# A change to a kernel

A Trainium2 kernel in raw Bass. Each change is traced through the code before it is run; then its result is given, and at the end why.

## The inputs

From the reference program:

~~~python
D_MODEL = 1024
BATCH = 1
SEQ = 512
DEPTH = 1
DEC_BATCH = 1
DEC_SEQ = 256
PAST_LEN = 128
MIX_W = D_MODEL
ATT_W = MIX_W // 2
ATT_HEADS = 4
ATT_V_DIM = ATT_W // ATT_HEADS
ATT_QK_DIM = ATT_V_DIM // 2
ROT_DIM = ATT_QK_DIM // 4
ROPE_THETA = 500000.0
Q_BLOCK = 128
M_W = MIX_W - ATT_W
M_HEADS = 4
M_HEAD_DIM = M_W // M_HEADS
M_CHUNK = 128
CONV_K = 5
N_GATES = 4 * M_HEADS
SPLITS = (ATT_W, ATT_W, ATT_W, M_W, M_W, M_W, M_W, N_GATES)
PROJ_W = sum(SPLITS)
SPLIT_AT = tuple(sum(SPLITS[:j + 1]) for j in range(len(SPLITS) - 1))
PEER_HEADS = 8
PEER_QDIM = 256
PEER_HALF = PEER_QDIM // 2
N_KEYS = 128
N_EXPERTS = N_KEYS * N_KEYS
PEER_TOPK = 16
PEER_BLOCK = 128
PLE_DIM = 256
EPS = 1e-6
kernel_name = "hymba_diffattn_mlstm_peer_encoder"
_drawn_inputs = setup_inputs
def setup_inputs(seed: int = 0) -> dict:
    key = jax.random.key(seed)
    ks = jax.random.split(key, 24)
    f32 = jnp.float32
    nrm = lambda k, shape, scale: jax.random.normal(k, shape, f32) * scale
    gain = lambda k, shape: 1.0 + 0.02 * jax.random.normal(k, shape, f32)
    f_bias = jnp.linspace(3.0, 6.0, M_HEADS, dtype=f32)
    zb = jnp.zeros((M_HEADS,), f32)
    gate_off = jnp.stack([zb, f_bias, zb, f_bias])
    gate_bias = (0.1 * jax.random.normal(ks[6], (DEPTH, 4, M_HEADS), f32) + gate_off).reshape(DEPTH, N_GATES)
    return {
        "x_prompt": nrm(ks[0], (BATCH, SEQ, D_MODEL), 1.0),
        "x_sample": nrm(ks[1], (DEC_BATCH, DEC_SEQ, D_MODEL), 1.0),
        "p_prompt": nrm(ks[2], (DEPTH, BATCH, SEQ, PLE_DIM), 1.0),
        "p_sample": nrm(ks[3], (DEPTH, DEC_BATCH, DEC_SEQ, PLE_DIM), 1.0),
        "norm_mix": gain(ks[4], (DEPTH, D_MODEL)),
        "w_in": nrm(ks[5], (DEPTH, D_MODEL, PROJ_W), D_MODEL ** -0.5),
        "gate_bias": gate_bias,
        "conv_qk": nrm(ks[7], (DEPTH, CONV_K, 2 * M_W), CONV_K ** -0.5),
        "lambda_qk": nrm(ks[8], (DEPTH, 4, ATT_QK_DIM), 0.1),
        "attn_gain": gain(ks[9], (DEPTH, ATT_V_DIM)),
        "mlstm_gain": gain(ks[10], (DEPTH, M_W)),
        "w_out": nrm(ks[11], (DEPTH, MIX_W, D_MODEL), MIX_W ** -0.5),
        "norm_ffn": gain(ks[12], (DEPTH, D_MODEL)),
        "peer_wq": nrm(ks[13], (DEPTH, D_MODEL, PEER_HEADS * PEER_QDIM), D_MODEL ** -0.5),
        "peer_subkeys": nrm(ks[14], (DEPTH, PEER_HEADS, 2, N_KEYS, PEER_HALF), PEER_HALF ** -0.5),
        "peer_u": nrm(ks[15], (DEPTH, N_EXPERTS, D_MODEL), D_MODEL ** -0.5),
        "peer_v": nrm(ks[16], (DEPTH, N_EXPERTS, D_MODEL), PEER_HEADS ** -0.5),
        "norm_ple": gain(ks[17], (DEPTH, D_MODEL)),
        "ple_w_gate": nrm(ks[18], (DEPTH, D_MODEL, D_MODEL), D_MODEL ** -0.5),
        "ple_w_proj": nrm(ks[19], (DEPTH, PLE_DIM, D_MODEL), PLE_DIM ** -0.5),
        "norm_final": gain(ks[20], (D_MODEL,)),
    }
def setup_inputs(seed=0):
    import zlib
    import numpy as np
    out = dict(_drawn_inputs(seed))
    spreads = {}
    factors = {'attn_gain': 9.719,
     'mlstm_gain': 8.529,
     'norm_ffn': 9.068,
     'norm_ple': 64.0,
     'norm_final': 8.674}
    for name, (base, spread) in spreads.items():
        noise = np.random.default_rng([zlib.crc32(name.encode()), seed]).standard_normal(out[name].shape)
        drawn = base * np.exp(spread * noise) if base else spread * noise
        out[name] = __import__('jax').numpy.asarray(drawn.astype(out[name].dtype))
    for name, factor in factors.items():
        out[name] = (out[name] * factor).astype(out[name].dtype)
    return out
~~~

## The kernel

This version passes the check below. Parts that the changes do not touch are left out, as marked.

~~~python
from contextlib import ExitStack
import concourse.bass as bass
from concourse import mybir
ALU = mybir.AluOpType
ACT = mybir.ActivationFunctionType
AX = mybir.AxisListType
F32 = mybir.dt.float32
U32 = mybir.dt.uint32
BF16 = mybir.dt.bfloat16
P = 128
D = 1024
DC = D // P
NT = 6
TOK = NT * P
H = 4
HALF = 8
QK = 64
PH = 8
K16 = 16
NSLOT = PH * K16
# ... lines 21 to 24 left out
NK = 128
# ... lines 26 to 37 left out
NGRP = NK // GRP
NS = 2
URING = 3
BLOCKS = [("mq", 1536), ("mk", 2048), ("mv", 2560), ("mo", 3072), ("aq", 0), ("ak", 512), ("av", 1024)]
GATE0 = 3584
# ... lines 43 to 50 stand in the diff
        "comb_done": 8, "cnorm": 4, "ctrans": 4, "cat_hi": 4, "bc_done": 4, "num_used": 8,
         "cvar": 2, "crstd": 2, "pads_made": 3}
def norms_before(k, event):
    earlier = NORMS[:NORMS.index(k)]
    tiles = sum(NORM_TILES[e] for e in earlier)
    return {"ssq": tiles, "var": tiles, "rstd": tiles, "hn": tiles, "trans": 2 * tiles, "hi": 2 * tiles, "hT": 2 * tiles}[event]
# ... lines 57 to 76 left out
DOTS = [("dot", r // P, r % P) for r in range(NS * NSLOT)]
# ... lines 78 to 81 left out
def plan_mixing():
# ... lines 83 to 93 left out
        if g < TILES["A"]:
            at["cat", g] = take(dots, 4 if g < 2 else 0)
        at["out", g] = take(dots, (2, 2, 2, 2, 4, 4, 2, 0)[g])
    for q in range(2 * PH):
        at["wq", q] = take(second, 2) + take(dots, 2 if q < 15 else 0)
    return at, dots
def dots_at(plan, points):
    return sum(1 for p in points for step in plan[p] if step[0] == "dot")
def row_places(early, wide):
    last, uses, out = [-1] * 6, [0] * 6, []
    for r in range(2 * NS * NSLOT):
        b = min(range(3 if r < early else 6 if r < wide else 4), key=lambda n: last[n])
        uses[b] += 1
        out.append((b, last[b] + 1, uses[b]))
        last[b] = r
    return out
FIRST = 14
TILE_SLOTS = 27
def unit_slot(u):
    t, j = divmod(u, P // TU)
    return FIRST + TILE_SLOTS * t + TILE_SLOTS * j // (P // TU)
def plan_up(dots):
    at = [[] for _ in range(NK + 1)]
    sparse = dots[:]
    row = [("row", r // P, r % P) for r in range(NS * NSLOT)]
    cut = sum(1 for d in dots if d[1] == 0)
# ... lines 120 to 138 left out
    for n in range(FIRST + ND * TILE_SLOTS, NK - 1):
        at[n] += take(sparse, 3)
    return at, sparse
MIX_PLAN, LEFT = plan_mixing()
EARLY = dots_at(MIX_PLAN, [("slot", i) for i in range(3 * TILES["A"])])
LATER = [("att", m) for m in range(H * TILES["A"])] + [("cat", t) for t in range(TILES["A"])] + [("out", g) for g in range(2 * TILES["A"])]
# ... lines 145 to 151 stand in the diff
LEFT = LEFT[:len(LEFT) - TAIL_ROWS]
DOWN_PLAN = [LEFT[len(LEFT) * n // (NK - 2):len(LEFT) * (n + 1) // (NK - 2)] for n in range(NK - 2)] + [[], []]
def hymba_layer(nc, x_a, x_b, pT_a, pT_b, norm_mix, w_in, gate_w, gate_b, conv_w, lambda_qk, attn_gain,
                mlstm_gain, w_out, norm_ffn, peer_wq, subkeysT, uT, peer_u, peer_v, norm_ple,
                ple_w_gate, ple_w_proj, norm_final, rope, y_a, y_b):
    ctx = ExitStack()
    with ctx:
        def sb(name, shape, dt=F32):
            return ctx.enter_context(nc.sbuf_tensor(name, shape, dt))
# ... lines 161 to 164 left out
        def view(at, *dims):
            n = 1
            for d in dims:
                n *= d
            assert at + n <= WORDS, (at, dims)
            v = arena[:, at:at + n]
            if len(dims) == 2:
                return v.rearrange("p (a b) -> p a b", a=dims[0])
            if len(dims) == 3:
                return v.rearrange("p (a b c) -> p a b c", a=dims[0], b=dims[1])
            return v
# ... lines 176 to 182 left out
        X_AT, HT_AT, W_AT = 0, NT * D, NT * D + 4096
# ... lines 184 to 188 left out
        WS_AT = AV_AT + 2048
        WBC_AT = WS_AT + 4096
        SEL_AT = WBC_AT + 1024
        NOW_AT = SEL_AT + 1024
# ... lines 193 to 196 left out
        X = view(X_AT, NT, D)
        W = view(W_AT, 2, DC, 512)
        Ws = [halves(W_AT + b * 4096, 4096, 2, DC, 512) for b in range(2)]
# ... lines 200 to 203 left out
        hT = {"B": halves(NOW_AT, 2 * P * DC, 2, DC, 2 * P), "A": halves(HT_AT, 4 * P * DC, 2, DC, 4 * P)}
# ... lines 205 to 216 left out
        hn = view(WS_AT, 2, D)
# ... lines 218 to 231 left out
        xn = view(XN_AT, NS, D)
        norm_out = {"mixB": hn, "mixA": hn, "ffnB": xn, "ffnA": hn}
# ... lines 234 to 238 left out
        found = halves(CAND_AT, NSLOT * K16 // 2, NSLOT // 2, K16, 2)
        u_rows = [view(ROW_AT + i * D, D) for i in range(URING)]
        u_rows += [view(SEL_AT, D), view(VM_AT, D), view(VM_AT + D, D)]
        xs = halves(PRE_AT, 4096, 2, DC, DTOK)
        xh, xl = xs[:, 0], xs[:, 1]
        hF = {"B": hT["B"], "A": xs}
        uf = view(MT_AT, 4, DC * NK)
        UB_AT = VM_AT
        uh = [halves(UB_AT + i * 1024, 512, DC, NK) for i in range(4)]
        ul = [halves(UB_AT + i * 1024 + 512, 512, DC, NK) for i in range(4)]
# ... lines 249 to 251 left out
        gst = [view(W_AT + i * NK * PART, NK, PART) for i in range(2)]
        gst_a = view(WS_AT + 2048, 2, DTOK)
        gf = [view(HT_AT + i * GRP * DTOK, PARTS, GRP * PART) for i in range(2)]
        vbf = [arena[:, at:at + GRP * D].bitcast(BF16).rearrange("p (a k n) -> p a k n", a=2, k=GRP)
               for at in (UB_AT, PRE_AT)]
        vf = [view(at, GRP, D) for at in (AV_AT, MT_AT)]
        af = [view(at, GRP, DTOK) for at in (NOW_AT, CAND_AT)]
        abf = [arena[:, at:at + GRP * DTOK].bitcast(BF16).rearrange("p (a k n) -> p a k n", a=2, k=GRP)
               for at in (XN_AT, WS_AT + 2048 + 1024)]
# ... lines 261 to 266 stand in the diff
        yt = view(UB_AT, 4, D)
        pT = view(NOW_AT, 2, TOK)
        wp = view(NOW_AT + 2 * TOK, 2, D)
        sig = view(AV_AT, 2, 512)
        plp = view(AV_AT + 1024, 2, 512)
        assert NOW_AT + 2 * TOK + 2 * D <= XN_AT
        small = sb("small", [P, 1024])
        spos = [0]
        def tiny(*dims, dt=F32):
# ... lines 276 to 285 left out
            elif len(dims) == 3:
# ... lines 287 to 296 left out
        ssq = tiny(NT)
        var = tiny(NT)
        rstd = tiny(NT)
# ... lines 300 to 354 left out
        ps = ctx.enter_context(nc.psum_tensor("ps", [P, 8, 512], F32))
        x_ready = [sem(f"x_ready{t}") for t in range(NT)]
# ... lines 357 to 363 left out
        N = {e: sem(f"norm_{e}") for e in ("ssq", "var", "rstd", "hn", "trans", "hi", "hT")}
# ... lines 365 to 380 left out
        row_used = sem("row_used")
# ... lines 382 to 393 left out
        weighed, ah_done, act_done, dn_done = sem("weighed"), sem("ah_done"), sem("act_done"), sem("dn_done")
        x_done = sem("x_done")
        ple_ready = sem("ple_ready")
        pg_done, pg_sig, pp_used = sem("pg_done"), sem("pg_sig"), sem("pp_used")
        y_ready, y_out = sem("y_ready"), [sem("y_out0"), sem("y_out1")]
# ... lines 399 to 437 left out
        def _(sp):
# ... lines 439 to 452 left out
            def load_x(t):
                sp.dma_start(X[:, t], x_rows(t)).then_inc(x_ready[t], 16)
# ... lines 455 to 474 left out
            sp.wait_ge(N["hn"], norms_before("mixA", "hn") + 4)
            sp.dma_start(lq, lambda_qk.rearrange("(o a) b -> o a b", o=1).to_broadcast([P, 4, QK])).then_inc(lam_ready, 16)
            for s in ORDER:
                nt = TILES[s]
                first = w_index(s, 0)
# ... lines 480 to 487 left out
                else:
                    for i in range(2):
                        sp.wait_ge(w_stored[i], 16 * ((PER_SEQ + 3 - i) // 2))
# ... lines 491 to 538 left out
            sp.wait_ge(best_ready, NT)
# ... lines 540 to 548 left out
            sp.wait_ge(u_split, NK)
            load_v(2)
            load_v(3)
            for n in (2 * PER_SEQ, 2 * PER_SEQ + 1):
                load_block(n)
            for i in range(2):
                sp.wait_ge(ga_out[i], 16 * NK // 2)
# ... lines 556 to 559 left out
                load_v(2 * g + 1)
                load_a(2 * g + 1)
            sp.dma_start(wbc2, row_of(norm_ple)).then_inc(wbc_ready, 16)
            sp.wait_ge(act_done, NK)
            sp.dma_start(pT[:, :, 0:512], pT_a.rearrange("(c p) n -> p c n", p=P)).then_inc(ple_ready, 16)
# ... lines 565 to 575 stand in the diff
        def _(pool):
            g = nc.gpsimd
            g.memset(ident[:], 0.0).then_inc(mk, 1)
            g.iota(iota16, pattern=[[1, K16]], base=0, channel_multiplier=0,
                   allow_small_or_imprecise_dtypes=True).then_inc(mk, 1)
            g.iota(iota_f, pattern=[[1, NK]], base=0, channel_multiplier=0,
# ... lines 582 to 586 left out
            g.tensor_copy(iota_pairs, iota_f.unsqueeze(2).to_broadcast([P, NK, 2])).then_inc(mk, 1)
# ... lines 588 to 611 left out
            def gather(r):
                place, free, _ = PLACES[r]
                i, k = divmod(r % (NS * NSLOT), NSLOT)
                if k == 0 and r < NS * NSLOT:
                    pool.wait_ge(idx_ready, i + 1)
                if free:
                    pool.wait_ge(row_used, free)
                g.indirect_dma_start(out=u_rows[place], out_offset=None, in_=peer_u if r < NS * NSLOT else peer_v,
                                     in_offset=bass.IndirectOffsetOnAxis(ap=idx[:, i, k:k + 1], axis=0),
                                     ).then_inc(row_ready[place], 16)
            pads("B")
            for slot in SLOTS["B"]:
                for kind, h, j in slot:
                    if kind == "weights":
# ... lines 626 to 629 left out
            pool.wait_ge(w_split, 2 * (PER_SEQ + 2))
# ... lines 631 to 635 left out
            for i, slot in enumerate(SLOTS["A"]):
# ... lines 637 to 639 left out
                while sent < EARLY and (PLACES[sent][1] == 0 or slot_of[PLACES[sent][1] - 1] < i):
                    gather(sent)
                    sent += 1
            for r in range(sent, EARLY):
# ... lines 644 to 646 left out
            done = EARLY + dots_at(MIX_PLAN, LATER)
            for r in range(EARLY, done + 2):
# ... lines 649 to 657 left out
                    gather(sent)
                    sent += 1
            for r in range(sent, 2 * NS * NSLOT):
                gather(r)
# ... lines 662 to 668 stand in the diff
                        if n >= 2:
                            pe.wait_ge(N["hT"], norms_before(k, "hT") + n - 1)
                        src = out_of[:, i % 2]
                        for c in range(4):
                            mm = nc.tensor.transpose(ps[:, half, c * P:(c + 1) * P],
                                                     src[:, (4 * half + c) * P:(4 * half + c + 1) * P], ident[:])
                        mm.then_inc(N["trans"], 1)
            def contract(out, lhs, rhs, n=DC):
                for c in range(n):
                    mm = nc.tensor.matmul(out, lhs(c), rhs(c), start=(c == 0), stop=(c == n - 1))
                return mm
            PASSES = ((0, 0), (0, 1), (1, 0))
            def wait_block(n, c=0):
                if n >= PER_SEQ:
                    if c == 0:
                        pe.wait_ge(w_ready[n % 2], 16 * ((n - PER_SEQ) // 2 + 1))
                elif c % 4 == 0:
                    pe.wait_ge(w_split, 2 * n + c // 4 + 1)
            def contract3(out, lhs, rhs, block=None, lo=0, hi=DC):
                for c in range(lo, hi):
                    if block is not None:
                        wait_block(block, c)
                    for a, b in PASSES:
                        mm = nc.tensor.matmul(out, lhs(a, c), rhs(b, c), start=(c == 0 and a + b == 0),
                                              stop=(c == DC - 1 and a == 1))
                return mm
# ... lines 695 to 700 left out
            def project(s, i, grp):
# ... lines 702 to 705 left out
                for f in range(4 if name in ("mq", "mk") else nt):
# ... lines 707 to 711 left out
                    if name in ("mq", "mk"):
                        mm = contract3(ps[:, 2 + grp % 4, 0:nt * P], lambda a, c: Wn[:, a, c, f * P:(f + 1) * P],
                                       lambda b, c: hT[s][:, b, c, :], block)
                    else:
                        mm = contract3(ps[:, 2 + grp % 4, :], lambda a, c: hT[s][:, a, c, f * P:(f + 1) * P],
                                       lambda b, c: Wn[:, b, c, :], block)
                    mm.then_inc(q["proj_done"], 1)
                    grp += 1
                return grp
            def columns(s):
# ... lines 722 to 725 left out
                for t in range(nt):
                    nc.tensor.transpose(ps[:, 6, t * 36:(t + 1) * 36], gates[s]["i"][:, t * P:(t + 1) * P], ident[0:36, 0:36])
                    mm = nc.tensor.transpose(ps[:, 7, t * 36:(t + 1) * 36], gates[s]["f"][:, t * P:(t + 1) * P], ident[0:36, 0:36])
                mm.then_inc(q["cols_trans"], 1)
# ... lines 730 to 735 left out
            def mixing_slots(s):
                q, nt = Q[s], TILES[s]
                def broadcast(h):
                    if h >= 1:
                        pe.wait_ge(q["w_exp"], 2 * nt * h)
                    for d in range(2):
                        out = ps[:, 2 * d, :] if s == "A" else ps[:, 1, 256 * d:256 * d + 256]
                        mm = nc.tensor.matmul(out, sel[:, d * H + h], gates[s]["M"], start=True, stop=True)
                    mm.then_inc(q["bc_done"], 1)
# ... lines 745 to 752 left out
                def weighted_sums(h, i):
# ... lines 754 to 757 left out
                    for d in range(2):
                        js = range(0, i + 1) if d == 0 else range(i, nt)
                        for j in js:
                            mm = nc.tensor.matmul(ps[:, 4, d * 129:(d + 1) * 129],
                                                  ws[s][:, d, j, i * P:(i + 1) * P], vm[s][:, j, h, :],
                                                  start=(j == js[0]), stop=(j == js[-1]))
                    mm.then_inc(q["num_done"], 1)
                def qk_transposes(u):
# ... lines 766 to 768 left out
                    for c in range(4):
                        mm = nc.tensor.transpose(ps[:, 5, c * P:(c + 1) * P], stg[s][:, u % 2, c * P:(c + 1) * P], ident[:])
                    mm.then_inc(q["qk_trans"], 1)
# ... lines 772 to 796 left out
            def attend(s):
                q, nt = Q[s], TILES[s]
                MU = nt * H
                def scores_of(m):
# ... lines 801 to 803 left out
                    for c in range(2):
                        mm = nc.tensor.matmul(ps[:, 2 * (m % 2) + c, 0:nt * P], aT[s][QK * c:QK * c + QK, h, t * P:(t + 1) * P],
                                              aT[s][QK * c:QK * c + QK, H + h, :], start=True, stop=True)
                    mm.then_inc(q["sc_done"], 1)
                def turn(m):
# ... lines 809 to 811 left out
                    for c in range(nt):
                        mm = nc.tensor.transpose(ps[:, 4 + m % 2, c * P:(c + 1) * P], comb[:, m % 2, c * P:(c + 1) * P], ident[:])
                    mm.then_inc(q["ctr_done"], 1)
# ... lines 815 to 833 left out
            def mix_out(s):
                q, nt = Q[s], TILES[s]
                def turn_heads(t):
# ... lines 837 to 841 left out
                    for k, x in enumerate((att[s], mo[s])):
                        for h in range(H):
                            mm = nc.tensor.transpose(ps[:, 6 * (t % 2) + k, h * P:(h + 1) * P], x[:, t, h * P:(h + 1) * P], ident[:])
                        mm.then_inc(q["ctrans"], 1)
                def out(i, t):
# ... lines 847 to 851 left out
                    contract3(ps[:, 2 + g % 4, :], lambda a, c: catT[s][:, a, c, t * P:(t + 1) * P],
                              lambda b, c: Ws[n % 2][:, b, c, :], n if t == 0 else None).then_inc(q["out_done"], 1)
# ... lines 854 to 860 left out
            def queries(s):
# ... lines 862 to 864 left out
                pe.wait_ge(N["hT"], norms_before(k, "hT") + 2 * nt)
                pe.wait_ge(subk_ready, 16 * (1 + ORDER.index(s)))
                def score(h):
# ... lines 868 to 870 left out
                    for t in range(nt):
                        mm = nc.tensor.matmul(ps[:, 6 + h % 2, t * P:(t + 1) * P], qT[s][:, h % 2, t * P:(t + 1) * P],
                                              subk[s][:, h, :], start=True, stop=True)
                    mm.then_inc(q["ps_done"], 1)
# ... lines 875 to 885 left out
            pe.wait_ge(N["hT"], norms_before("mixB", "hT") + 4)
# ... lines 887 to 898 left out
            pe.wait_ge(N["hT"], norms_before("mixA", "hT") + 8)
# ... lines 900 to 910 left out
            def up(n):
# ... lines 912 to 914 left out
                for c in range(DC):
                    for w, x in ((uh, xh), (uh, xl), (ul, xh)):
                        mm = nc.tensor.matmul(ps[:, n % 2, :], w[n % 4][:, c, :], x[:, c, :],
                                              start=(c == 0 and w is uh and x is xh),
                                              stop=(c == DC - 1 and w is ul))
                mm.then_inc(up_done, 1)
            def gate_matrices(u):
# ... lines 922 to 924 left out
                for i in range(TU):
                    for part in range(2):
                        mm = nc.tensor.matmul(ps[:, 2 + 2 * (u % 2) + i // 4, (i % 4) * P:(i % 4 + 1) * P],
                                              oh[:, u % 2, 0, i // 2, :, i % 2], oh[:, u % 2, 2 + part, i // 2, :, i % 2],
                                              start=(part == 0), stop=(part == 1))
                mm.then_inc(g_mm, 1)
            def turn_tables(t):
                pe.wait_ge(gate_ready, NS + t + 1)
                for i, e in enumerate((e1, e2, gate)):
                    mm = nc.tensor.transpose(ps[:, 6, i * P:(i + 1) * P], e, ident[:])
                mm.then_inc(tab_trans, 1)
            units = 0
            for n in range(NK):
# ... lines 938 to 944 left out
            pe.wait_ge(gelu_done, NK)
            pe.wait_ge(g_evac, UNITS)
            pe.wait_ge(tab_done, 3 * ND)
            for n in range(NK):
                b, k = n // GRP % 2, n % GRP
                pe.wait_ge(vl_done, n + 1)
                pe.wait_ge(act_done, n + 1)
                for t in range(ND):
                    for pa, pv in ((0, 0), (0, 1), (1, 0)):
                        for half in range(2):
# ... lines 955 to 985 stand in the diff
                    if ready:
                        act.wait_ge(ready[0], ready[1] + i * ready[2])
                    if i >= 1:
                        act.wait_ge(N["ssq"], norms_before(k, "ssq") + i)
                    a.activation(scratch, X[:, t], ACT.Square, accum_out=ssq[:, t:t + 1]).then_inc(N["ssq"], 1)
# ... lines 991 to 998 stand in the diff
                                 ps[:, half, :].rearrange("p (c n) -> p c n", c=4), ACT.Copy).then_inc(N["hi"], 1)
            def cast_w(n):
                if n == PER_SEQ:
                    act.wait_ge(N["hn"], norms_before("mixA", "hn") + 4)
                elif n > PER_SEQ:
                    act.wait_ge(w_stored[PER_SEQ % 2], 16 * (PER_SEQ // 2 + 1))
                elif n >= 2:
# ... lines 1006 to 1051 left out
            def mixing_slots(s, fill):
                q, t0, nt = Q[s], FIRST_TILE[s], TILES[s]
                def mlstm_exps(h, j):
# ... lines 1055 to 1057 left out
                    for d in range(2):
                        lo, hi = (j * P, nt * P) if d == 0 else (0, (j + 1) * P)
                        src = ps[:, 2 * d, lo:hi] if s == "A" else ps[:, 1, 256 * d + lo:256 * d + hi]
                        r = 32 * d + h
                        a.activation(ws[s][:, d, j, lo:hi], src, ACT.Exp, bias=acol[:, t0 + j, r:r + 1]).then_inc(q["w_exp"], 1)
# ... lines 1063 to 1088 left out
            def attend(s):
                q, t0, nt = Q[s], FIRST_TILE[s], TILES[s]
                MU = nt * H
                def exps(m):
# ... lines 1093 to 1097 left out
                    for c in range(2):
                        a.activation(prob[:, m % 2, c, 0:nt * P], ps[:, 2 * (m % 2) + c, 0:nt * P], ACT.Exp,
                                     bias=nmax[:, m % 2, c:c + 1], scale=QK ** -0.5,
                                     accum_out=z[:, m % 2, c:c + 1]).then_inc(q["prob_exp"], 1)
# ... lines 1102 to 1106 left out
                def take_att(m):
# ... lines 1108 to 1114 left out
                    a.activation(junk_sq, ps[:, 6 + m % 2, 0:P], ACT.Square, scale=r0, accum_out=ass_[:, col:col + 1]).then_inc(q["att_done"], 1)
# ... lines 1116 to 1122 left out
            def mix_out(s):
# ... lines 1124 to 1126 left out
                a.activation(ars[:, cols], ars[:, cols], ACT.Sqrt).then_inc(q["crstd"], 1)
                a.activation(mrs[:, cols], mrs[:, cols], ACT.Sqrt).then_inc(q["crstd"], 1)
# ... lines 1129 to 1135 left out
            def queries(s):
# ... lines 1137 to 1148 left out
                for h in range(2 * PH):
# ... lines 1150 to 1152 left out
                    elif h == 0:
                        act.wait_ge(subk_ready, 16 * (1 + ORDER.index(s)))
# ... lines 1155 to 1165 left out
            def cast_u(n):
                act.wait_ge(u_ready[n % 4], 16 * (n // 4 + 1))
                if n < 2:
                    act.wait_ge(row_used, WIDE)
# ... lines 1170 to 1223 left out
            early = len(MIX_PLAN["middle", 0]) // 2
            grp = take_projection("A", 2, grp)
            background(MIX_PLAN["middle", 0][:early])
            columns("A")
            grp = take_projection("A", 3, grp)
            background(MIX_PLAN["middle", 0][early:])
# ... lines 1230 to 1242 left out
            def evacuate(u):
# ... lines 1244 to 1248 left out
                    at = TU * (u % 4) + 4 * b
                    ins = a.activation(gst[p % 2][:, :, at:at + 4].rearrange("p k t -> p t k"),
                                       ps[:, 2 + 2 * (u % 2) + b, :].rearrange("p (t k) -> p t k", t=4), ACT.Copy)
                ins.then_inc(g_evac, 1)
                if u % 4 == 3:
                    act.wait_ge(g_evac, u + 1)
                    act.dma_start(scr_g[p], gst[p % 2]).then_inc(g_out[p % 2], 16)
            act.wait_ge(N["hT"], norms_before("pleA", "hT"))
            load_scores(2)
            cast_u(2)
            units = 0
            for n in range(NK):
                if n + 3 < NK:
                    cast_u(n + 3)
                gelu(n)
# ... lines 1264 to 1267 left out
            def cast_v(n):
# ... lines 1269 to 1271 left out
                if n >= 2 * GRP:
                    act.wait_ge(dn_done, n - 2 * GRP + 1)
# ... lines 1274 to 1278 left out
            act.wait_ge(up_done, NK)
            act.wait_ge(dots_done, NS)
            for n in range(4):
                cast_v(n)
            for n in range(NK):
                if n + 4 < NK:
# ... lines 1285 to 1307 stand in the diff
            steps = [0]
            def link(ins):
                steps[0] += 1
                ins.then_inc(dve_step, 1)
                dve.wait_ge(dve_step, steps[0])
            def variance(k, tiles, i):
                c = slice(tiles[i], tiles[i] + 1)
                dve.wait_ge(N["ssq"], norms_before(k, "ssq") + i + 1)
                link(v.tensor_scalar(var[:, c], ssq[:, c], 1.0 / D, EPS, ALU.mult, ALU.add))
                v.reciprocal(var[:, c], var[:, c]).then_inc(N["var"], 1)
# ... lines 1318 to 1340 stand in the diff
                    v.tensor_tensor(into[:, 1][at], ps[:, half, :].rearrange("p (c n) -> p c n", c=4), into[:, 0][at],
                                    ALU.subtract).then_inc(N["hT"], 1)
            def split_w(n):
                for part in range(2):
                    b = 2 * n + part
                    dve.wait_ge(w_hi, b + 1)
                    if NIN <= n < NIN + 2:
                        for c in range(4):
                            ins = v.scalar_tensor_tensor(Ws[n % 2][:, 1, 4 * part + c], raw[b % 3][:, c],
                                                         again08 if part == 0 else mgain[:, c:c + 1],
                                                         Ws[n % 2][:, 0, 4 * part + c], ALU.mult, ALU.subtract)
# ... lines 1352 to 1355 left out
            def norm(k, tiles, gain, loads, into):
                ahead = len(tiles) if k == "mixA" else 0
                for i in range(ahead):
                    variance(k, tiles, i)
                for i in range(len(tiles) + 1):
                    if i + ahead < len(tiles):
                        variance(k, tiles, i + ahead)
                    if i >= 1:
                        scaled(k, tiles, i - 1, gain, loads, into)
                    if i >= 2 and k == "mixA":
# ... lines 1366 to 1374 stand in the diff
                dve.wait_ge(gw_ready, 32)
                if s == "A":
                    for i in range(2):
                        dve.wait_ge(w_stored[i], 16 * ((PER_SEQ + 3 - i) // 2))
                for kind, name in enumerate(("i", "f")):
# ... lines 1380 to 1383 left out
                v.scalar_tensor_tensor(gates[s]["e"], gates[s]["f"], -1.0, gates[s]["f"], ALU.mult, ALU.max).then_inc(q["gate_abs"], 1)
            def convolve(s, c):
                q, n = Q[s], TILES[s] * P
                dve.wait_ge(q["proj_copied"], c + 1)
                dst = mT[s][:, c, :]
                for k in range(5):
                    w = convw[:, c, k:k + 1]
                    if k == 0:
                        ins = v.tensor_scalar(dst, pre[s][:, c, 0:n], w, None, ALU.mult)
                    else:
                        ins = v.scalar_tensor_tensor(dst, pre[s][:, c, k:k + n], w, dst, ALU.mult, ALU.add)
# ... lines 1395 to 1397 left out
            def scans(s):
# ... lines 1399 to 1401 left out
                def scan(dst, x, op):
# ... lines 1403 to 1409 left out
            def mixing_slots(s, fill):
# ... lines 1411 to 1425 left out
                def mlstm_weights(h, j):
# ... lines 1427 to 1429 left out
                    for d in range(2):
                        lo, hi = (j * P, nt * P) if d == 0 else (0, (j + 1) * P)
# ... lines 1432 to 1434 left out
                def mlstm_out(h, t):
# ... lines 1436 to 1445 left out
                    v.scalar_tensor_tensor(hs, num[:, 1, 0:P], rden[:, 1:2], hs, ALU.mult, ALU.add).then_inc(q["num_used"], 1)
# ... lines 1447 to 1450 left out
                    v.tensor_tensor_reduce(hs, o, o, 1.0, 0.0, ALU.mult, ALU.add, mss[:, col:col + 1]).then_inc(q["mem_squared"], 1)
# ... lines 1452 to 1463 left out
            def attend(s, fill):
                q, nt = Q[s], TILES[s]
                MU = nt * H
                def maxima(m):
# ... lines 1468 to 1470 left out
                    v.tensor_scalar(nmax[:, m % 2], nmax[:, m % 2], QK ** -0.5, None, ALU.mult).then_inc(q["nm_done"], 1)
                def combine(m):
# ... lines 1473 to 1481 left out
                    v.scalar_tensor_tensor(comb[:, k, 0:nt * P], p1, nl, p0, ALU.mult, ALU.add).then_inc(q["comb_done"], 1)
# ... lines 1483 to 1489 left out
            def mix_out(s, fill):
# ... lines 1491 to 1499 left out
                for t in range(nt):
                    for arr, r in ((att[s], ars), (mo[s], mrs)):
                        x = arr[:, t].rearrange("p (h n) -> p h n", h=H)
                        c0 = (t0 + t) * H
                        v.tensor_tensor(x, x, r[:, c0:c0 + H].unsqueeze(2).to_broadcast([P, H, P]),
                                        ALU.mult).then_inc(q["cnorm"], 1)
# ... lines 1506 to 1535 left out
            def queries(s, fill):
                q, t0, nt = Q[s], FIRST_TILE[s], TILES[s]
                k = "ffn" + s
                tiles = range(t0, t0 + nt)
# ... lines 1540 to 1560 left out
            def background(plan):
                for kind, i, k in plan:
                    if kind == "keys":
# ... lines 1564 to 1566 left out
                        last = top16(topv[:, h, half], topi[:, h, half], now[:, k * P:(k + 1) * P])
                        if k == 2 * PH - 1:
                            last.then_inc(chosen, 1)
# ... lines 1570 to 1579 left out
                    elif kind == "best":
                        last = top16(bestv[:, k], bestc[:, k], cand[:, k])
# ... lines 1582 to 1613 left out
                    elif kind == "scale":
# ... lines 1615 to 1618 left out
                        into = gate_of[:, i].rearrange("p (h n) -> p h n", h=PH) if i < NS else g3
                        v.tensor_tensor(into, g3, gsum.unsqueeze(2).to_broadcast([P, PH, K16]), ALU.mult).then_inc(gate_ready, 1)
# ... lines 1621 to 1629 left out
                    elif kind == "dot":
                        r = NSLOT * i + k
                        place, _, uses = PLACES[r]
                        dve.wait_ge(row_ready[place], 16 * uses)
                        x = u_rows[place]
                        v.tensor_tensor_reduce(x, x, xn[:, i], 1.0, 0.0, ALU.mult, ALU.add, dots[:, i, k:k + 1]).then_inc(row_used, 1)
                        if k == NSLOT - 1:
                            dve.wait_ge(row_used, r + 1)
                            v.memset(rz[:, 0], 0.0).then_inc(dots_done, 1)
                    elif kind == "coef":
                        dve.wait_ge(coef_gelu, i + 1)
                        v.tensor_tensor(coef[:, i], coef[:, i], gate_of[:, i], ALU.mult).then_inc(coef_done, 1)
                    elif kind == "row":
                        r = NSLOT * i + k
                        place, _, uses = PLACES[NS * NSLOT + r]
                        dve.wait_ge(row_ready[place], 16 * uses)
                        if k == 0:
                            dve.wait_ge(coef_done, i + 1)
                        dve.wait_ge(row_used, NS * NSLOT + r)
                        x = X[:, 4 + i]
                        v.scalar_tensor_tensor(x, u_rows[place], coef[:, i, k:k + 1], x, ALU.mult, ALU.add).then_inc(row_used, 1)
# ... lines 1651 to 1672 left out
            v.tensor_scalar(again08, again, 1.0 - LAM_INIT, None, ALU.mult).then_inc(lam_done, 1)
# ... lines 1674 to 1704 left out
            def build(u):
# ... lines 1706 to 1718 left out
                v.tensor_tensor(tables[:, 2:4], tables[:, 1].unsqueeze(1).to_broadcast(shape), weights,
                                ALU.mult).then_inc(oh_ready, 1)
# ... lines 1721 to 1730 left out
            def weigh(n):
# ... lines 1732 to 1737 left out
                v.tensor_tensor(x3, x3, gf[b][:, :, k * PART:(k + 1) * PART], ALU.mult).then_inc(weighed, 1)
# ... lines 1739 to 1750 left out
            for n in range(NK):
                if n + 2 < NK:
                    weigh(n + 2)
                if n + 3 < NK:
# ... lines 1755 to 1785 stand in the diff
    from concourse.bass_utils import run_bass_kernel_spmd
    def arr(name):
        return np.ascontiguousarray(inputs[name])
    w_in = arr("w_in")[0]
    gb = arr("gate_bias")[0]
    gate_w = np.zeros((D, 2, 36), w_in.dtype)
# ... lines 1792 to 1801 left out
    arrays = {
# ... lines 1803 to 1811 left out
        "uT": arr("peer_u")[0].reshape(NK, NK, DC, P).transpose(1, 3, 2, 0).reshape(NK, P, DC * NK),
# ... lines 1813 to 1823 left out
~~~

## The check

Each version is built for the chip and then run in the instruction-level simulator with its race detector on. The run must end, and the outputs must be finite and agree with the reference within bounds. A version can fail by a data race, a semaphore race, a deadlock, NaN or inf, wrong values, a read of memory that it has not written, or a refusal by the build. The simulator fills memory that was never written with NaN and refuses most reads of bytes that still belong to an earlier tile.

## Change 1, to the kernel above

~~~diff
--- before.py
+++ after.py
@@ -43,8 +43,11 @@
 NIN = len(BLOCKS)
 PER_SEQ = NIN + 2 + 4
 CHOICE_STEPS = 2 * PH + 1 + PH + 4 + 1
-NORMS = ("mixB", "mixA", "ffnB", "ffnA", "pleA", "pleB", "finA", "finB")
-NORM_TILES = {"mixB": 2, "mixA": 4, "ffnB": 2, "ffnA": 4, "pleA": 4, "pleB": 2, "finA": 4, "finB": 2}
+NORMS = ("mixB", "mixA", "ffnB", "ffnA", "ple4", "pleA", "ple5", "fin", "fin5")
+NORM_TILES = {"mixB": 2, "mixA": 4, "ffnB": 2, "ffnA": 4, "ple4": 1, "pleA": 4, "ple5": 1, "fin": 5, "fin5": 1}
+PLE_TILES = {"ple4": (4,), "pleA": (0, 1, 2, 3), "ple5": (5,)}
+PLE_GROUPS = [(4, 0), (4, 1)] + [(t, i) for i in range(2) for t in range(4)] + [(5, 0), (5, 1)]
+LAST_TILES = (4, 0, 1, 2, 3, 5)
 ONCE = {"conv_done": 8, "silu_done": 8, "ps_done": 16, "pq_copied": 16, "nm_done": 8, "mem_squared": 8, "rope_done": 4,
         "gates_done": 2, "gates_copied": 2, "gate_abs": 1, "gate_exp": 1, "gate_ln": 1, "rows_done": 1,
         "cols_trans": 1, "cols_done": 2, "s_done": 8, "w_mask": 16, "sc_done": 8, "ctr_done": 8, "combT_done": 8, "prob_exp": 16,
@@ -145,7 +148,7 @@
 WIDE = EARLY + dots_at(MIX_PLAN, LATER + [("wq", q) for q in range(12)])
 PLACES = row_places(EARLY, WIDE)
 UP_PLAN, LEFT = plan_up(LEFT)
-TAIL_SHARE = (5, 5, 5, 5, 5, 4, 2, 0)
+TAIL_SHARE = (4, 4, 4, 4, 4, 4, 4, 3)
 TAIL_ROWS = sum(TAIL_SHARE)
 LAST_ROWS = LEFT[len(LEFT) - TAIL_ROWS:]
 TAIL_PLAN = [take(LAST_ROWS, n) for n in TAIL_SHARE]
@@ -261,6 +264,7 @@
         assert AV_AT + GRP * D <= WS_AT + 2048 and WS_AT + 2048 + 1024 + GRP * DTOK <= SEL_AT
         hT_all = halves(PRE_AT, DC * TOK, 2, DC, TOK)
         hn2 = view(HT_AT, 2, D)
+        hn4 = view(WBC_AT, 1, D)
         junk2 = view(HT_AT + 2 * D, D)
         wbc2 = view(WS_AT + 2048, D)
         wbc3 = view(HT_AT + 3 * D, D)
@@ -565,11 +569,11 @@
             sp.dma_start(wp, ple_w_proj.rearrange("(c p) n -> p c n", p=P)).then_inc(ple_ready, 16)
             sp.dma_start(pT[:, :, 512:TOK], pT_b.rearrange("(c p) n -> p c n", p=P)).then_inc(ple_ready, 16)
             sp.dma_start(wbc3, row_of(norm_final)).then_inc(fin_ready, 16)
-            for t in range(NT):
-                sp.wait_ge(y_ready, t + 1)
+            for k, t in enumerate(LAST_TILES):
+                sp.wait_ge(y_ready, k + 1)
                 dst = y_a if t < 4 else y_b
                 r = (t if t < 4 else t - 4) * P
-                sp.dma_start(dst[r:r + P, :], yt[:, t % 4]).then_inc(y_out[t // 4], 16)
+                sp.dma_start(dst[r:r + P, :], yt[:, k % 4]).then_inc(y_out[t // 4], 16)
             sp.wait_ge(y_out[0], 16 * 4)
             sp.wait_ge(y_out[1], 16 * 2)
         @block.gpsimd
@@ -662,7 +666,7 @@
         @block.tensor
         def _(pe):
             def norm_transposes(k, tiles, out_of):
-                for i, t in enumerate(tiles):
+                for i in tiles:
                     pe.wait_ge(N["hn"], norms_before(k, "hn") + i + 1)
                     for half in range(2):
                         n = 2 * i + half
@@ -955,31 +959,47 @@
                             mm = nc.tensor.matmul(ps[:, 2 * t + half, :], abf[b][:, pa, k, t * P:(t + 1) * P],
                                                   vbf[b][:, pv, k, half * 512:half * 512 + 512],
                                                   start=(n == 0 and pa + pv == 0), stop=(n == NK - 1 and pa == 1))
-                mm.then_inc(dn_done, 1)
+                    if n == NK - 1:
+                        mm.then_inc(dn_done, 1)
+                if n < NK - 1:
+                    mm.then_inc(dn_done, 1)
+            def ple_group(g):
+                t, i = PLE_GROUPS[g]
+                k = {0: "ple4", 2: "pleA", 10: "ple5"}.get(g)
+                if k:
+                    pe.wait_ge(N["hT"], norms_before(k, "hT") + 2 * NORM_TILES[k])
+                n = 2 * PER_SEQ + i
+                if g < 2:
+                    wait_block(n)
+                if g >= 2:
+                    pe.wait_ge(pp_used, g - 1)
+                contract3(ps[:, 2 + 2 * (g % 2), :], lambda a, c: hT_all[:, a, c, t * P:(t + 1) * P],
+                          lambda b, c: Ws[n % 2][:, b, c, :])
+                contract(ps[:, 3 + 2 * (g % 2), :], lambda c: pT[:, c, t * P:(t + 1) * P],
+                         lambda c: wp[:, c, 512 * i:512 * i + 512], 2).then_inc(pg_done, 1)
+            pe.wait_ge(x_done, 1)
+            norm_transposes("ple4", range(1), hn4)
             pe.wait_ge(x_done, 3)
-            for k, tiles in (("pleA", range(4)), ("pleB", range(4, NT))):
-                norm_transposes(k, tiles, hn2)
-                pe.wait_ge(N["hT"], norms_before(k, "hT") + 2 * len(tiles))
-                pe.wait_ge(ple_ready, 48)
-                for i in range(2):
-                    n = 2 * PER_SEQ + i
-                    wait_block(n)
-                    for t in tiles:
-                        g = 2 * tiles[0] + len(tiles) * i + t - tiles[0]
-                        if g >= 2:
-                            pe.wait_ge(pp_used, g - 1)
-                        contract3(ps[:, 2 + 2 * (g % 2), :], lambda a, c: hT_all[:, a, c, t * P:(t + 1) * P],
-                                  lambda b, c: Ws[n % 2][:, b, c, :])
-                        contract(ps[:, 3 + 2 * (g % 2), :], lambda c: pT[:, c, t * P:(t + 1) * P],
-                                 lambda c: wp[:, c, 512 * i:512 * i + 512], 2).then_inc(pg_done, 1)
+            pe.wait_ge(ple_ready, 48)
+            ple_group(0)
+            norm_transposes("pleA", range(2), hn2)
+            ple_group(1)
+            norm_transposes("pleA", range(2, 4), hn2)
+            for g in range(2, 9):
+                ple_group(g)
+            norm_transposes("ple5", range(1), hn2)
+            for g in range(9, 12):
+                ple_group(g)
         @block.scalar
         def _(act):
             a = nc.scalar
+            def root_of(k, tiles, i):
+                act.wait_ge(N["var"], norms_before(k, "var") + i + 1)
+                c = slice(tiles[i], tiles[i] + 1)
+                a.activation(rstd[:, c], var[:, c], ACT.Sqrt).then_inc(N["rstd"], 1)
             def norm(k, tiles, scratch, loaded=0, ready=None):
                 def root(i):
-                    act.wait_ge(N["var"], norms_before(k, "var") + i + 1)
-                    c = slice(tiles[i], tiles[i] + 1)
-                    a.activation(rstd[:, c], var[:, c], ACT.Sqrt).then_inc(N["rstd"], 1)
+                    root_of(k, tiles, i)
                 for i, t in enumerate(tiles):
                     if loaded:
                         act.wait_ge(x_ready[t], loaded)
@@ -991,8 +1011,8 @@
                     if i >= 1:
                         root(i - 1)
                 root(len(tiles) - 1)
-            def norm_halves(k, n, into, first=0):
-                for i in range(2 * n):
+            def norm_halves(k, n, into, first=0, lo=0):
+                for i in range(2 * lo, 2 * n):
                     t, half = first + i // 2, i % 2
                     act.wait_ge(N["trans"], norms_before(k, "trans") + i + 1)
                     a.activation(into[:, 0, 4 * half:4 * half + 4, t * P:(t + 1) * P],
@@ -1285,23 +1305,31 @@
                     cast_v(n + 4)
                 cast_product(n)
                 background(DOWN_PLAN[n])
+                if n == NK - 8:
+                    act.wait_ge(row_used, NS * NSLOT + NSLOT)
+                    a.activation(hn4[:, 0], X[:, 4], ACT.Square, accum_out=ssq[:, 4:5]).then_inc(N["ssq"], 1)
+                elif n == NK - 6:
+                    root_of("ple4", (4,), 0)
             def gates_of(lo, hi):
                 for g in range(lo, hi):
                     act.wait_ge(pg_done, g + 1)
                     if g >= 2:
                         act.wait_ge(pp_used, g - 1)
                     a.activation(sig[:, g % 2], ps[:, 2 + 2 * (g % 2), :], ACT.Sigmoid).then_inc(pg_sig, 1)
+            norm_halves("ple4", 1, hT_all, 4)
             norm("pleA", range(4), junk2, ready=(x_done, 1, 1))
-            norm_halves("pleA", 4, hT_all)
-            gates_of(0, 7)
-            act.wait_ge(row_used, 2 * NS * NSLOT)
-            norm("pleB", range(4, NT), junk2)
-            gates_of(7, 8)
-            norm_halves("pleB", 2, hT_all, 4)
-            act.wait_ge(pp_used, 8)
-            norm("finA", range(4), junk2)
-            gates_of(8, 12)
-            norm("finB", range(4, NT), junk2, ready=(pp_used, 11, 1))
+            gates_of(0, 1)
+            norm_halves("pleA", 2, hT_all)
+            gates_of(1, 2)
+            norm_halves("pleA", 4, hT_all, lo=2)
+            gates_of(2, 8)
+            norm("ple5", (5,), junk2, ready=(row_used, 2 * NS * NSLOT, 0))
+            gates_of(8, 9)
+            norm_halves("ple5", 1, hT_all, 5)
+            gates_of(9, 10)
+            norm("fin", LAST_TILES[:5], junk2, ready=(pp_used, 6, 1))
+            gates_of(10, 12)
+            norm("fin5", (5,), junk2, ready=(pp_used, 12, 1))
         @block.vector
         def _(dve):
             v = nc.vector
@@ -1318,23 +1346,26 @@
             def scaled(k, tiles, i, gain, loads, into):
                 t = tiles[i]
                 dve.wait_ge(N["rstd"], norms_before(k, "rstd") + i + 1)
-                if i == 0 and k in ("finA", "finB"):
+                if i == 0 and k in ("fin", "fin5"):
                     dve.wait_ge(fin_ready, 16)
                 elif i == 0:
                     dve.wait_ge(wbc_ready, 16 * loads)
-                if k == "pleB":
-                    dve.wait_ge(N["trans"], norms_before("pleA", "trans") + 2 * (i + 3))
-                elif k == "finB":
-                    dve.wait_ge(y_out[0], 16 * 4)
-                elif k != "finA" and i >= 2:
+                if k == "ple5":
+                    dve.wait_ge(N["trans"], norms_before("pleA", "trans") + 2 * 3)
+                elif k == "fin" and i == 4:
+                    dve.wait_ge(y_out[1], 16)
+                elif k == "fin5":
+                    dve.wait_ge(y_out[0], 16)
+                elif k != "fin" and i >= 2:
                     dve.wait_ge(N["trans"], norms_before(k, "trans") + 2 * (i - 1))
                 elif k == "mixA":
                     dve.wait_ge(N["trans"], norms_before("mixB", "trans") + 2 * (i + 1))
-                v.scalar_tensor_tensor(into[:, t % 4 if k in ("finA", "finB") else i % 2], X[:, t], rstd[:, t:t + 1], gain,
-                                       ALU.mult, ALU.mult).then_inc(y_ready if k in ("finA", "finB") else N["hn"], 1)
+                place = LAST_TILES.index(t) % 4 if k in ("fin", "fin5") else i % 2
+                v.scalar_tensor_tensor(into[:, place], X[:, t], rstd[:, t:t + 1], gain,
+                                       ALU.mult, ALU.mult).then_inc(y_ready if k in ("fin", "fin5") else N["hn"], 1)
             def low_parts(k, i):
                 into = {"mixB": hT["B"], "mixA": hT["A"], "ffnB": hF["B"], "ffnA": hF["A"]}.get(k, hT_all)
-                t = i + (4 if k == "pleB" else 0)
+                t = PLE_TILES[k][i] if k in PLE_TILES else i
                 for half in range(2):
                     dve.wait_ge(N["hi"], norms_before(k, "hi") + 2 * i + half + 1)
                     at = (slice(None), slice(4 * half, 4 * half + 4), slice(t * P, (t + 1) * P))
@@ -1366,9 +1397,7 @@
                         low_parts(k, i - 2)
                     if i >= 3 and k == "pleA":
                         low_parts(k, i - 3)
-                if k in ("pleA", "pleB"):
-                    low_parts(k, len(tiles) - 2)
-                if k in ("mixA", "pleA", "pleB"):
+                if k == "mixA":
                     low_parts(k, len(tiles) - 1)
             def gate_rows(s):
                 q = Q[s]
@@ -1755,31 +1784,42 @@
                     split_v(n + 3)
                 split_product(n)
                 background(DOWN_PLAN[n])
-            dve.wait_ge(dn_done, NK)
+                if n == NK - 7:
+                    variance("ple4", (4,), 0)
+                elif n == NK - 3:
+                    scaled("ple4", (4,), 0, wbc2, 4, hn4)
             for t in range(ND):
+                dve.wait_ge(dn_done, NK + t)
+                if t == 3:
+                    low_parts("ple4", 0)
                 for half in range(2):
                     x = X[:, t, half * 512:half * 512 + 512]
                     ins = v.tensor_tensor(x, ps[:, 2 * t + half, :], x, ALU.add)
                 ins.then_inc(x_done, 1)
-            def gated(lo, hi, first, count):
+            def gated(lo, hi):
                 for g in range(lo, hi):
-                    i, t = (g - 2 * first) // count, first + (g - 2 * first) % count
+                    t, i = PLE_GROUPS[g]
                     dve.wait_ge(pg_sig, g + 1)
                     if g >= 2:
                         dve.wait_ge(pp_used, g - 1)
                     link(v.tensor_tensor(plp[:, g % 2], ps[:, 3 + 2 * (g % 2), :], sig[:, g % 2], ALU.mult))
                     x = X[:, t, 512 * i:512 * i + 512]
                     v.tensor_tensor(x, x, plp[:, g % 2], ALU.add).then_inc(pp_used, 1)
-                    if first == 0:
+                    if g < len(TAIL_PLAN):
                         background(TAIL_PLAN[g])
             norm("pleA", range(4), wbc2, 4, hn2)
-            gated(0, 7, 0, 4)
-            dve.wait_ge(row_used, 2 * NS * NSLOT)
-            norm("pleB", range(4, NT), wbc2, 4, hn2)
-            gated(7, 8, 0, 4)
-            norm("finA", range(4), wbc3, 1, yt)
-            gated(8, 12, 4, 2)
-            norm("finB", range(4, NT), wbc3, 1, yt)
+            low_parts("pleA", 1)
+            gated(0, 2)
+            low_parts("pleA", 2)
+            low_parts("pleA", 3)
+            gated(2, 8)
+            norm("ple5", (5,), wbc2, 4, hn2)
+            gated(8, 9)
+            low_parts("ple5", 0)
+            gated(9, 10)
+            norm("fin", LAST_TILES[:5], wbc3, 1, yt)
+            gated(10, 12)
+            norm("fin5", (5,), wbc3, 1, yt)
 def kernel(**inputs):
     import numpy as np
     import concourse.bacc as bacc
~~~

### Trace

1. The diff, hunk by hunk.
 - NORMS, NORM_TILES: the count bases for the N[...] semaphores; PLE_TILES, PLE_GROUPS, LAST_TILES: the tiles and their order.
 - TAIL_SHARE: (5,5,5,5,5,4,2,0) becomes (4,4,4,4,4,4,4,3).
 - `hn4 = view(WBC_AT, 1, D)`: a new buffer in the arena.
 - SP stores: order LAST_TILES, slot `k % 4` of yt, y_out[t // 4].
 - PE: per-tile dn_done at the last n, `ple_group`, interleaved transposes into ps[:, half].
 - ACT: Square and root of tile 4 inside the down loop, norm_halves with `lo`, a new tail order.
 - DVE: variance and scaled of tile 4 inside the down loop, a per-tile dn_done wait, a new tail order.

2. Constants. The old tail sum is 31 and the new one is 4*7+3 = 31, so TAIL_ROWS is unchanged. NORM totals before "ple4" are 2+4+2+4 = 12 tiles. Bases are ple4 12, pleA 13, ple5 17, fin 18, fin5 23. `norms_before("pleA","hT")` appears in an unchanged ACT line, `act.wait_ge(N["hT"], norms_before("pleA", "hT"))`, before the up loop. Formerly it meant 24, all layer norms done. It now means 2*13 = 26, which includes the two hT increments of ple4.

3. Who raises N["hT"] to 26? The increments in low_parts are `.then_inc(N["hT"], 1)`, two per tile. The 25th and 26th come from `low_parts("ple4", 0)`, which DVE executes after the down loop, at `if t == 3`, behind `dve.wait_ge(dn_done, NK + t)`. Does the ACT wait sit before the up loop's work? The printed text shows it after `evacuate` and before `load_scores(2)`, `cast_u(2)`, and `for n in range(NK)` holding `gelu(n)`.

4. Can any increments reach 26 without ACT passing that line? Up to that point hT collects 2 per tile for mixB, mixA, ffnB and ffnA: 4+8+4+8 = 24. The norms that go through `low_parts` printed elsewhere are keyed by those names. A different sum could exist only if another hT increment hid in left-out lines. The old PE wait for pleA, `norms_before(k, "hT") + 2 * len(tiles)` = 24+8, is satisfied after low_parts of four pleA tiles, so in the passing code the count before pleA was at least 24. Could extra increments have made it 26? If two extra existed, that PE wait would pass one tile early and read hT_all before tile 3 was written. Queries' `norms_before(k,"hT") + 2 * nt` likewise counts exactly two per tile. So 24 is the total.

5. Could ACT's line be passed through the DVE anyway? `low_parts("ple4", 0)` waits on `N["hi"]` at 2*12+1 = 25 and 26, from `norm_halves("ple4", 1, hT_all, 4)`, which ACT issues after its down loop. ACT's queue runs in program order, and its blocked wait stands before the up loop. So hi never reaches 25, hT never reaches 25, and ACT's wait for 26 never ends. The cycle is ACT waits hT 26 → DVE low_parts ple4 → hi 25 → ACT. It also closes through dn_done: `act.wait_ge(up_done, NK)`, the gelu counts and `pe.wait_ge(gelu_done, NK)` all stand behind the same blocked line. This holds on every schedule.

6. Is the unchanged line really in the new version? The hunk around ACT starts at 1285 and the DVE hunk at 1318; line 1257 or so, in the printed text between them and `evacuate`, appears in no hunk. The name is a literal string, "pleA", which still exists in NORMS, so no ValueError is raised and the number silently shifts from 24 to 26.

7. Remaining places: the ple4 Square on ACT. `act.wait_ge(row_used, NS * NSLOT + NSLOT)` at n = 120 asks for 384. Rows of X[:, 4] are i = 0, r = 0..127, each incrementing after `dve.wait_ge(row_used, NS*NSLOT + r)`. The last brings row_used to 256+128 = 384, consistent, provided those rows sit outside the 31 tail rows, which belong to i = 1 (r from 225). The rows are due in LEFT or UP plans, so this closes.

8. DVE at n = 121 calls `variance("ple4", (4,), 0)`, waiting ssq 13, raised by ACT at n = 120; ACT root at n = 122 waits var 13; DVE scaled at n = 125 waits rstd 13. The order is feasible if the cast and weigh waits of those iterations are not tightly coupled; those lines are left out. hn4 at WBC_AT covers WBC_AT to SEL_AT, 1024 words. wbc2 is at WS_AT+2048, ending WS_AT+3072, and abf's second buffer begins there, with the assert bounding it by SEL_AT. abf's second view spans GRP * DTOK words from WS_AT+3072. WBC_AT is WS_AT+4096, so the two overlap if GRP*DTOK exceeds 1024. DTOK appears to be 512 (`ps[:, n % 2, :]` receives x of DTOK columns), and GRP is in the left-out lines, so the overlap stays undecided; it would matter only once the down loop is reached.

9. PE dn_done: n < 127 gives one each, 127, and the last n gives one per t, reaching 127+4 = 131 = NK+3. DVE waits NK+t = 128..131, which fits. The banks of ple_group are 2..5 while transposes use 0 and 1; bank 2t+half additions for t = 1, 2 precede x_done 3, so PE's `pe.wait_ge(x_done, 3)` covers banks 2 to 5. For banks 0 and 1, `pe.wait_ge(x_done, 1)` covers t = 0. These close.

10. Final stores: y_out[1] for tile 4 gives 16, `dve.wait_ge(y_out[1], 16)` before slot 0 is rewritten at i = 4 (tile 3), and slot 1 by tile 5 after y_out[0] reaches 16. With tiles 0, 1, 2 in flight on y_out[0], 16 can be met by mixed increments, since the Trainium skill's DMA page says increments of several DMAs sharing one semaphore may fill a count before the first lands. That would be a semaphore race, but only in the last stage. It is met long after the up loop.

11. Ranking. The ACT wait at 26 is certain on every schedule and comes before the expert up loop. It stops ACT for good, so PE, DVE and SP soon run dry behind it. The y_out[0] wait at 16 is a second fault at the tail, never reached in a run that stops first. The forecast is a hang.

Verdict before the run: it deadlocks (chance of passing: 4 in 100).

### Result

The version deadlocked.

~~~text
DeadlockException: Deadlock detected!
simulate(): machine quiescent with 9 timeline(s) still parked — deadlock:
  Core 0: ACT waits for DVE, DVE waits for ACT.
  Core 0: ACT is stuck at I-15574 (EventSemaphore, just before kernel.py:1199): norm_hT (Sem128) is 24 and must be >= 26. DVE I-22827 (TensorTensor, kernel.py:1372) would add 1, but comes 2092 instructions after I-19542, where DVE is stuck; 13 more instructions would add to it.
  Core 0: DVE is stuck at I-19542 (TensorTensor, kernel.py:1564): uh_done (Sem215) is 2 and must be >= 3. ACT I-15578 (Activation, kernel.py:1192) would add 1, but comes 3 instructions after I-15574, where ACT is stuck; 125 more instructions would add to it.
  Core 0: PE is stuck at I-6460 (EventSemaphore, just before kernel.py:921): u_split (Sem216) is 2 and must be >= 3. DVE I-19542 (TensorTensor, kernel.py:1564) would add 1, but DVE is stuck at it; 125 more instructions would add to it.
  Core 0: SP is stuck at I-206 (DMACopy, kernel.py:523): u_split (Sem216) is 2 and must be >= 3. DVE I-19542 (TensorTensor, kernel.py:1564) would add 1, but DVE is stuck at it; 125 more instructions would add to it.
  Core 0: PL is stuck at I-1365 (RegisterMove, just before kernel.py:623): row_used (Sem207) is 87 and must be >= 88. DVE I-23246 (ISA, kernel.py:1664) would add 1, but comes 182 instructions after I-19542, where DVE i
~~~

## Trying a fix

Steps 3 to 5 found it: ACT at I-15574 sees norm_hT at 24 and wants 26, the base of "pleA" now that "ple4" precedes it; DVE waits for uh_done 3. The wait must name "ple4". Steps 8 and 10's overlap and shared count, plus a doubled `low_parts("pleA", 1)`, are mended too.

~~~diff
--- before.py
+++ after.py
@@ -265,5 +265,5 @@
         hT_all = halves(PRE_AT, DC * TOK, 2, DC, TOK)
         hn2 = view(HT_AT, 2, D)
-        hn4 = view(WBC_AT, 1, D)
+        hn4 = view(WS_AT, 1, D)
         junk2 = view(HT_AT + 2 * D, D)
         wbc2 = view(WS_AT + 2048, D)
@@ -1274,5 +1274,5 @@
                     act.wait_ge(g_evac, u + 1)
                     act.dma_start(scr_g[p], gst[p % 2]).then_inc(g_out[p % 2], 16)
-            act.wait_ge(N["hT"], norms_before("pleA", "hT"))
+            act.wait_ge(N["hT"], norms_before("ple4", "hT"))
             load_scores(2)
             cast_u(2)
@@ -1308,4 +1308,5 @@
                 if n == NK - 8:
                     act.wait_ge(row_used, NS * NSLOT + NSLOT)
+                    act.wait_ge(vl_done, NK - 4)
                     a.activation(hn4[:, 0], X[:, 4], ACT.Square, accum_out=ssq[:, 4:5]).then_inc(N["ssq"], 1)
                 elif n == NK - 6:
@@ -1356,5 +1357,5 @@
                     dve.wait_ge(y_out[1], 16)
                 elif k == "fin5":
-                    dve.wait_ge(y_out[0], 16)
+                    dve.wait_ge(y_out[0], 16 * 4)
                 elif k != "fin" and i >= 2:
                     dve.wait_ge(N["trans"], norms_before(k, "trans") + 2 * (i - 1))
@@ -1809,5 +1810,4 @@
                         background(TAIL_PLAN[g])
             norm("pleA", range(4), wbc2, 4, hn2)
-            low_parts("pleA", 1)
             gated(0, 2)
             low_parts("pleA", 2)
~~~

The base of "ple4" is 24, so ACT enters the up loop. GRP is likely 4; `hn4` then leaves abf's low half for vf[0] rows last split for expert 123, covered by `vl_done` 124. The in-norm loop already runs low part 1, so hT stays at two per tile. `y_out[0]` at 64 counts all four stores. The risk is that left-out lines use WS_AT, raise `vl_done` otherwise or hold another shifted base. Chance of passing: 77 in 100.

The patched version passed the check.

The run confirms that ACT passes the up loop and that the five edits pass together; it was not run on a chip. The base edit cures the fault. None was tested alone, and moving `hn4` rests on GRP and `vl_done` in left-out lines. If GRP is 4, the 1024 words at WS_AT, which is `AV_AT + 2048`, are the third row of `vf[0]`; that row last holds expert 122, not 123, so `vl_done` at 124 asks for one split more than the buffer needs. The `vl_done` wait adds order on ACT, and `y_out[0]` at 64 gives up the overlap of tile 5's scaling with the stores of tiles 1 to 3. A separate semaphore for tile 0's store would keep it.

## Why change 1 failed

The rule comes from the code: `norms_before` sums the tiles of every earlier entry in `NORMS`, so a wait that names an entry asks for everything that stands before it in the list. Before the change "pleA" directly followed "ffnA", and the literal name in the ACT line asked only for the four layer norms.

A chip would be harmed too: each engine runs its own stream and the wait cannot be met, so the code itself settles a hang.

The trace in hindsight. Steps 2, 3 and 5 decided it: the base, the increments placed after the down loop, the ring through ACT. The message confirms step 4's total of 24.

Step 10's second fault, `y_out[0]` at 16, was never run by itself; the code before the change waited for `16 * 4`, and the patched version does so again. Step 8 left the overlap of `hn4` open because GRP is left out. The patched version moves the buffer, so its pass does not settle whether the old place was at fault. Step 8's feasible order also rested on left-out lines; the patched version ran through it, with one more wait on ACT.

The trace missed a further fault, which the patch removes: `norm` already calls `low_parts("pleA", 1)` at i = 4, and the added call repeats it, raising hT by two too many. The message's "13 more" fits: with the increment that it names there are 14, which is 2 + 10 + 2.

To carry over. When a change inserts an entry into an ordered list from which semaphore thresholds are summed, recompute every threshold that names a later entry, including waits on lines the diff leaves alone, and check that the increments for the new entry can be issued before each such wait.
